# A change to a kernel

A Trainium2 kernel in raw Bass. Each change is traced through the code before it is run; then its result is given, and at the end why.

## The inputs

From the reference program:

~~~python
D_MODEL = 1024
BATCH = 1
SEQ = 512
DEPTH = 2
DEC_BATCH = 1
DEC_SEQ = 64
PAST_LEN = 512
CHUNK = 64
PLE_DIM = 256
HEAD_DIM = 64
NORM_EPS = 1e-6
NEG_BIG = -1e30
TINY = 1e-30
Q_BLOCK = 128
D_FF = 2816
MLA_HEADS = 6
MLA_Q_LORA = 256
MLA_KV_LORA = 128
MLA_NOPE = 64
MLA_ROPE = 32
MLA_V = 64
ROPE_BASE = 10000.0
SWA_HEADS = 6
SWA_KV_HEADS = 2
SWA_WINDOW = 128
SWA_WIN_CHUNKS = SWA_WINDOW // CHUNK
HG_HEADS = 4
HG_KEY = 64
HG_VAL = 64
MLA_IN = MLA_Q_LORA + MLA_KV_LORA + MLA_ROPE
SWA_IN = (SWA_HEADS + 2 * SWA_KV_HEADS) * HEAD_DIM
HG_IN = HG_HEADS * (2 * HG_KEY + 2 * HG_VAL)
D_IN = MLA_IN + SWA_IN + HG_IN
D_MIX = MLA_HEADS * MLA_V + SWA_HEADS * HEAD_DIM + HG_HEADS * HG_VAL
kernel_name = 'hybrid_mla_swa_hgrn2_streaming_step'
_drawn_inputs = setup_inputs
def setup_inputs(seed: int = 0) -> dict:
    key = jax.random.key(seed)
    ks = jax.random.split(key, 40)
    it = iter([ks[j] for j in range(40)])
    nrm = lambda shape, scale: jax.random.normal(next(it), shape, jnp.float32) * scale
    gain = lambda shape: 1.0 + 0.05 * jax.random.normal(next(it), shape, jnp.float32)
    return {
        'x_prompt': nrm((BATCH, SEQ, D_MODEL), 1.0),
        'x_sample': nrm((DEC_BATCH, DEC_SEQ, D_MODEL), 1.0),
        'p_prompt': nrm((DEPTH, BATCH, SEQ, PLE_DIM), 1.0),
        'p_sample': nrm((DEPTH, DEC_BATCH, DEC_SEQ, PLE_DIM), 1.0),
        'cache_mla_ckv': nrm((DEPTH, DEC_BATCH, PAST_LEN, MLA_KV_LORA), 1.0),
        'cache_mla_krope': nrm((DEPTH, DEC_BATCH, PAST_LEN, MLA_ROPE), 1.0),
        'cache_swa_k': nrm((DEPTH, DEC_BATCH, SWA_WINDOW, SWA_KV_HEADS, HEAD_DIM), 1.0),
        'cache_swa_v': nrm((DEPTH, DEC_BATCH, SWA_WINDOW, SWA_KV_HEADS, HEAD_DIM), 1.0),
        'state_hgrn': nrm((DEPTH, DEC_BATCH, HG_HEADS, HG_KEY, HG_VAL), 0.5),
        'ffn1_norm': gain((DEPTH, D_MODEL)),
        'ffn1_up': nrm((DEPTH, D_MODEL, 2 * D_FF), D_MODEL ** -0.5),
        'ffn1_down': nrm((DEPTH, D_FF, D_MODEL), D_FF ** -0.5),
        'mix_norm': gain((DEPTH, D_MODEL)),
        'w_in': nrm((DEPTH, D_MODEL, D_IN), D_MODEL ** -0.5),
        'mla_q_norm': gain((DEPTH, MLA_Q_LORA)),
        'mla_w_uq': nrm((DEPTH, MLA_Q_LORA, MLA_HEADS * (MLA_NOPE + MLA_ROPE)), MLA_Q_LORA ** -0.5),
        'mla_kv_norm': gain((DEPTH, MLA_KV_LORA)),
        'mla_w_ukv': nrm((DEPTH, MLA_KV_LORA, MLA_HEADS * (MLA_NOPE + MLA_V)), MLA_KV_LORA ** -0.5),
        'swa_sinks': nrm((DEPTH, SWA_HEADS), 0.5),
        'hg_lb_logits': nrm((DEPTH, HG_HEADS * HG_KEY), 0.5),
        'hg_out_norm': gain((DEPTH, HG_VAL)),
        'w_out': nrm((DEPTH, D_MIX, D_MODEL), D_MIX ** -0.5),
        'ffn2_norm': gain((DEPTH, D_MODEL)),
        'ffn2_up': nrm((DEPTH, D_MODEL, 2 * D_FF), D_MODEL ** -0.5),
        'ffn2_down': nrm((DEPTH, D_FF, D_MODEL), D_FF ** -0.5),
        'ple_norm': gain((DEPTH, D_MODEL)),
        'ple_gate': nrm((DEPTH, D_MODEL, D_MODEL), D_MODEL ** -0.5),
        'ple_proj': nrm((DEPTH, PLE_DIM, D_MODEL), PLE_DIM ** -0.5),
        'final_norm': gain((D_MODEL,)),
    }
def setup_inputs(seed=0):
    import zlib
    import numpy as np
    out = dict(_drawn_inputs(seed))
    spreads = {}
    factors = {'mla_q_norm': 8.0, 'swa_sinks': 8.0, 'hg_out_norm': 3.408, 'ple_norm': 4.861}
    for name, (base, spread) in spreads.items():
        noise = np.random.default_rng([zlib.crc32(name.encode()), seed]).standard_normal(out[name].shape)
        drawn = base * np.exp(spread * noise) if base else spread * noise
        out[name] = __import__('jax').numpy.asarray(drawn.astype(out[name].dtype))
    for name, factor in factors.items():
        out[name] = (out[name] * factor).astype(out[name].dtype)
    return out
~~~

## The kernel

This version passes the check below. Parts that the changes do not touch are left out, as marked.

~~~python
from contextlib import ExitStack
import numpy as np
import concourse.bass as bass
from concourse import mybir
F32 = mybir.dt.float32
F32R = mybir.dt.float32r
U8 = mybir.dt.uint8
ALU = mybir.AluOpType
ACT = mybir.ActivationFunctionType
AX = mybir.AxisListType
P = 128
DEPTH, D_MODEL, D_FF = 2, 1024, 2816
PROMPT, SAMPLE, PAST = 512, 64, 512
TOK = PROMPT + SAMPLE
HALF = TOK // 2
# ... lines 16 to 20 left out
MLA_SCALE = (NOPE + ROPE) ** -0.5
SWA_SCALE = 64 ** -0.5
# ... lines 23 to 30 left out
W_IN = ("f0", "f1", "q0", "q1", "i0", "i1", "ckv", "kr", "cq0", "cq1", "swk", "swv", "g0", "g1",
        "swq0", "swq1", "swq2", "spare")
BESIDE = {"ckv": ("V0", "V1"), "kr": ("K0", "K1"), "cq0": ("D0", "D1"), "cq1": ("L0", "L1"), "swk": ("L2", "L3"),
          "swv": ("L4", "L5"), "g0": ("L6", "L7"), "g1": ("H0", "L8"), "swq0": ("L9", "L10"),
          "swq1": ("L11", "L12"), "swq2": ("L13", "H1")}
# ... lines 36 to 43 left out
def plan():
    chunks, uses, last_use = {}, {}, []
    def use(name):
        uses[name] = len(uses)
    def chunk(name, *made):
# ... lines 49 to 51 left out
        last_use.append(len(uses) - 1)
# ... lines 53 to 61 left out
    for name in W_IN:
        if name == "spare":
            chunks[name] = len(chunks)
            last_use.append(len(uses) - 1)
# ... lines 66 to 74 left out
        if name == "g0":
            use("swv.turn")
# ... lines 77 to 79 left out
    for half in range(2):
        chunk(f"proj{half}", *(f"proj{half}.{m}" for m in range(4)))
        for m in range(4):
            chunk(f"gate{4 * half + m}")
            if half == 0 and m == 0:
                use("ple.norm")
    assert len(chunks) % W_SLOTS == 0
    return chunks, uses, last_use
CH, US, LAST = plan()
N_CH = len(CH)
# ... lines 90 to 96 stand in the diff
    pair, v = divmod(u, VARIANTS)
    return ("swa" if pair < 3 else "mla"), pair % 3, v
def unit_keys(u):
    kind, _, v = unit(u)
    if kind == "swa":
        return (128, 256, 256, 256, 192)[v]
    return (128, 256, 384, 512, PAST + SAMPLE)[v]
def unit_tiles(u):
    kind, _, v = unit(u)
    if kind == "swa":
        return ((0,), (0, 1), (1, 2), (2, 3), (4, 5))[v]
    return ((0,), (0, 1), (0, 1, 2), (0, 1, 2, 3), (4, 5, 6, 7, 8))[v]
def opens_mla_pair(u):
    return u < UNITS and u % VARIANTS == 0 and unit(u)[0] == "mla"
# ... lines 111 to 116 stand in the diff
        uses["s", u] = len(uses)
    return uses
X = score_uses()
S_USES = len(X) // 2
assert len(X) % 2 == 0
def out_tile(pair):
    return (pair + 3) % 6
class Event:
    def __init__(self, ctx, nc, name, per, seed=0):
        self.sem = ctx.enter_context(nc.semaphore(name))
        self.per, self.seed = per, seed
    def at(self, layer, count, more=0):
        return layer * self.per + (count + self.seed) + more
def hybrid_step(nc, x_t, p_t, w_all, uq, ukv, par_d, logits_d, cos_sin, ident_d, ones_d, head_ones_d, comb_d,
# ... lines 131 to 133 left out
    with ctx:
# ... lines 135 to 162 left out
        head_ones = place("head_ones", [P, P])
# ... lines 164 to 167 left out
        eps = place("eps", [P, 1])
# ... lines 169 to 187 left out
        S = place("S", [P, 2, N_HG + 2, 64])
# ... lines 189 to 197 left out
        tmp = place("tmp", [P, 2, TOK], at=hid_at)
# ... lines 199 to 229 left out
        ps = ctx.enter_context(nc.psum_tensor("ps", [P, 8, 512], F32))
        def slot(u):
            return ps[:, bank(u):bank(u) + 2, 0:HALF]
        def bank(u):
            return 2 * (u % (2 if beside_hgrn(u) else 4))
        def beside_hgrn(u):
            return US["ckv"] <= u <= US["swq2"]
        def hg_bank(name):
            return 4 + 2 * (STEPS.index(name) % 2)
        def hg_flat(name):
            b0 = hg_bank(name)
            return ps[:, b0:b0 + 2, :].rearrange("p a n -> p (a n)")
        def hg_chunks(b0, first, count):
            at = 64 * (first - 4 if first >= 4 else first)
            bank_no = b0 + (1 if first >= 4 else 0)
            return ps[:, bank_no, at:at + 64 * count]
        def blocks64(ap):
            return ap.rearrange("p (c t) -> p c t", t=HG_CHUNK)
        def halves(ap):
            return ap.rearrange("p (a n) -> p a n", a=2)
        def ev(name, per, seed=0):
            return Event(ctx, nc, name, per, seed)
# ... lines 252 to 255 left out
        drained = ev("drained", N_US, 4)
# ... lines 257 to 276 left out
        c_norm = ev("c_norm", 5)
# ... lines 278 to 287 left out
        V_ready = ev("V_ready", 2)
        kd_turned = ev("kd_turned", 2)
        kdT_ready = ev("kdT_ready", 2)
        half_made = ev("half_made", 18)
        dS_made = ev("dS_made", 2)
        S_ready = ev("S_ready", 2 * N_HG)
        lv_diff = ev("lv_diff", 24)
        lv_exp = ev("lv_exp", 12)
        lv_qk = ev("lv_qk", 24)
        A_made = ev("A_made", 14)
        A_taken = ev("A_taken", 14)
# ... lines 299 to 306 stand in the diff
        k_placed = ev("k_placed", 2)
        s_made = [ev(f"s_made{i}", S_USES) for i in range(2)]
        s_free = [ev(f"s_free{i}", 2 * S_USES, 2) for i in range(2)]
        scored = ev("scored", UNITS)
        bound_done = ev("bound_done", UNITS)
        exp_done = ev("exp_done", UNITS // 2)
        recip_done = ev("recip_done", UNITS)
        id_ready = ev("id_ready", UNITS)
        turned = ev("turned", UNITS)
        probT_ready = ev("probT_ready", UNITS)
        pv_done = ev("pv_done", UNITS)
# ... lines 318 to 327 left out
        out_flat = ps[:, 4:6, :].rearrange("p a n -> p (a n)")[:, 0:TOK]
        block = ctx.enter_context(nc.Block())
        def exp_wait(engine, layer, u):
            if unit(u)[0] == "swa":
                engine.wait_ge(exp_done.sem, exp_done.at(layer, u + 1))
            else:
                slot_wait(engine, layer, X["s", u])
        def slot_wait(engine, layer, x):
            engine.wait_ge(s_free[x % 2].sem, s_free[x % 2].at(layer, 2 * (x // 2 + 1)))
        def made_wait(engine, layer, x):
            engine.wait_ge(s_made[x % 2].sem, s_made[x % 2].at(layer, x // 2 + 1))
        def s_pair(x):
            return ps[:, 2 * (x % 2):2 * (x % 2) + 2, :]
        def s_flat(x):
            return s_pair(x).rearrange("p a n -> p (a n)")
        def by_itself(engine):
            engine.sem_inc(passed.sem, 1)
# ... lines 345 to 348 left out
        def _(sp):
# ... lines 350 to 356 left out
            with sp.Fori(0, DEPTH) as L:
# ... lines 358 to 368 left out
                sp.wait_ge(made.sem, made.at(L, US["swq2"] + 1))
# ... lines 370 to 374 left out
                sp.wait_ge(c_norm.sem, c_norm.at(L, 5))
# ... lines 376 to 378 left out
                sp.wait_ge(drained.sem, drained.at(L, US["swq2"] + 1))
# ... lines 380 to 388 left out
                by_itself(sp)
# ... lines 390 to 399 left out
        def _(act):
            act.dma_start(h[:, :, :], x_t).then_inc(x_in.sem, 16)
            act.dma_start(par[:, :], par_d[DEPTH]).then_inc(x_in.sem, 16)
            for dst, src in ((cs[:, :], cos_sin), (ident[:, :], ident_d), (ones[:, :], ones_d),
                             (head_ones[:, :], head_ones_d), (comb[:, :, :], comb_d), (dist[:, :], dist_d),
# ... lines 405 to 415 left out
            def root(layer, use, scale, out, k):
                act.wait_ge(made.sem, made.at(layer, US[use] + 1))
                act.activation(halves(out), slot(US[use]), ACT.Sqrt, bias=eps[:, 0:1], scale=scale) \
# ... lines 419 to 429 left out
            def ffn(L, f):
                for g, pairs in enumerate(FF_GROUPS):
                    c0, u0 = CH[f"{f}.{g}.up0"], US[f"{f}.{g}.up0"]
                    j0 = hid_before(f, g)
                    def two_pairs(i, c, u, tile, first):
                        for pr in range(2):
# ... lines 436 to 440 left out
                            act.wait_ge(drained.sem, drained.at(L, ug + 1, i * 4))
# ... lines 442 to 460 left out
                    for m in range(KD):
                        step(L, d0 + m)
                        act.wait_ge(drained.sem, drained.at(L, v0 + m + 1))
# ... lines 464 to 466 left out
            def mixer_inputs(L):
                for name in W_IN:
# ... lines 469 to 471 left out
                    if name == "q0":
                        act.wait_ge(drained.sem, drained.at(L, US["f1"] + 1))
                        act.activation(fx[:, :, :], fx[:, :, :], ACT.Exp, scale=-1.0).then_inc(f_exp.sem, 1)
                    if name == "i0":
                        act.wait_ge(drained.sem, drained.at(L, US["q1"] + 1))
# ... lines 477 to 492 left out
                    if name == "swq0":
                        head_out(L, 0)
                        act.wait_ge(drained.sem, drained.at(L, US["g1"] + 1))
# ... lines 496 to 498 left out
                    if name == "swv":
                        act.wait_ge(c_norm.sem, c_norm.at(L, 2))
# ... lines 501 to 505 left out
                act.wait_ge(O_out.sem, O_out.at(L, 4))
                act.activation(tmp[:, 0:2, :], hk[:, :, :], ACT.Square).then_inc(O_sq.sem, 1)
# ... lines 508 to 522 left out
            def head_out(L, j):
# ... lines 524 to 527 left out
                ins.then_inc(O_out.sem, 2)
            def project(L, pr):
                act_k, act_n, act_e, act_c, act_v = (X[i, pr] for i in "KNECV")
                values = mv[pr % 2]
                made_wait(act, L, act_k)
                act.activation(kT[0:64, 1, 0:1024], s_flat(act_k)[64:P, :], ACT.Copy) \
                   .then_inc(s_free[act_k % 2].sem, 1)
                made_wait(act, L, act_n)
                act.activation(halves(qT[0:64, 1, :]), s_pair(act_n)[64:P, :, 0:HALF], ACT.Copy) \
                   .then_inc(s_free[act_n % 2].sem, 1)
                made_wait(act, L, act_e)
                for a in range(2):
                    act.activation(kT[0:64, a, 1024:], s_pair(act_e)[64 * a:64 * a + 64, 0, 0:64], ACT.Copy)
                act.activation(values[0:64, 8, :], s_pair(act_e)[0:64, 1, 0:P], ACT.Copy) \
                   .then_inc(s_free[act_e % 2].sem, 2)
                made_wait(act, L, act_c)
                act.activation(halves(qT[64:96, 1, :]), s_pair(act_c)[96:P, :, 0:HALF], ACT.Copy) \
                   .then_inc(s_free[act_c % 2].sem, 1)
                made_wait(act, L, act_v)
                act.activation(values[:, 0:8, :].rearrange("p (a t) v -> p a (t v)", a=2), s_pair(act_v), ACT.Copy) \
                   .then_inc(s_free[act_v % 2].sem, 2)
            def softmax_exp(L, u):
                kind, pr, v = unit(u)
                b, x, nk = u % 2, X["s", u], unit_keys(u)
# ... lines 552 to 555 left out
                for a in range(1 if v == 4 else 2):
                    if kind == "swa":
                        ins = act.activation(prob[:, b, a, 0:nk + 1], score[:, b, a, 0:nk + 1], ACT.Exp,
                                             bias=stat[:, b, 2 + a:3 + a], scale=SWA_SCALE,
# ... lines 560 to 562 left out
                    elif v < 4:
                        act.activation(prob[:, b, a, 0:nk], s_pair(x)[:, a, 0:nk], ACT.Exp,
                                       bias=stat[:, b, 2 + a:3 + a], scale=MLA_SCALE,
                                       accum_out=stat[:, b, 4 + a:5 + a]).then_inc(s_free[x % 2].sem, 1)
                    else:
                        act.activation(flat[:, 0:nk], s_flat(x)[:, 0:nk], ACT.Exp, bias=stat[:, b, 2:3],
                                       scale=MLA_SCALE, accum_out=stat[:, b, 4:5]).then_inc(s_free[x % 2].sem, 2)
            def copy_t(L, u):
# ... lines 571 to 574 left out
                if v == 4:
                    act.activation(probT[0:64, u % 2, 1, 0:P], ps[0:64, 7, 0:P], ACT.Copy)
                    act.activation(probT[:, u % 2, 0, 0:P * (n - 1)], ps[:, 6, 0:P * (n - 1)], ACT.Copy) \
                       .then_inc(probT_ready.sem, 1)
                else:
                    act.activation(probT[:, u % 2, :, 0:P * n], ps[:, 6:8, 0:P * n], ACT.Copy) \
                       .then_inc(probT_ready.sem, 1)
            def outputs(L, pair):
                act.wait_ge(pv_done.sem, pv_done.at(L, VARIANTS * (pair + 1)))
                if pair == 3:
                    act.wait_ge(O_norm.sem, O_norm.at(L, 3))
                act.activation(hid_hi[:, out_tile(pair), :], out_flat, ACT.Copy).then_inc(att_hi.sem, 1)
# ... lines 587 to 596 stand in the diff
                    if u and u % VARIANTS == 0:
# ... lines 598 to 603 stand in the diff
                        softmax_exp(L, u + 3)
                    if u == HEAD_HI:
                        act.wait_ge(O_norm.sem, O_norm.at(L, 4))
                        act.activation(hid_hi[:, 6:8, :], hk[:, :, :], ACT.Copy).then_inc(O_hi.sem, 1)
                outputs(L, PAIRS - 1)
            with act.Fori(0, DEPTH) as L:
                ffn(L, "ffn1")
                mixer_inputs(L)
                attention(L)
                for m in range(KD):
                    step(L, CH[f"out{m}"])
                    act.wait_ge(drained.sem, drained.at(L, US[f"out{m}"] + 1))
# ... lines 616 to 618 left out
                for half in range(2):
                    step(L, CH[f"proj{half}"])
                    for m in range(4 * half, 4 * half + 4):
# ... lines 622 to 624 left out
                        act.wait_ge(drained.sem, drained.at(L, US[f"gate{m}"] + 1))
# ... lines 626 to 631 left out
            act.activation(halves(r[:, :]), slot(0), ACT.Sqrt, bias=eps[:, 0:1]).then_inc(root_done.sem, 1)
        @block.vector
        def _(dve):
            dve.memset(eps[:, :], EPS).then_inc(drained.sem, 4)
# ... lines 636 to 644 left out
            def inverse(layer, use, roots, out, early=None):
                dve.wait_ge(root_done.sem, root_done.at(layer, roots))
                if early is None:
                    dve.reciprocal(out, out).then_inc(drained.sem, 1)
                    dve.wait_ge(drained.sem, drained.at(layer, US[use] + 1))
# ... lines 650 to 652 left out
            def scaled(layer, u, out, more=0):
                dve.wait_ge(made.sem, made.at(layer, u + 1, more * 4))
                return dve.tensor_tensor(out, slot(u), halves(r[:, :]), ALU.mult)
# ... lines 656 to 683 left out
            def ffn(L, f):
                roots = 1 if f == "ffn1" else 5
                for g, pairs in enumerate(FF_GROUPS):
                    c0, u0 = CH[f"{f}.{g}.up0"], US[f"{f}.{g}.up0"]
                    j0 = hid_before(f, g)
                    def two_pairs(i, c, u, tile, first):
                        for pr in range(2):
# ... lines 691 to 695 left out
                            scaled(L, ug, halves(gate[:, pr, :]), i).then_inc(drained.sem, 1)
                            if not (first and pr == 0):
                                step(L, c + 2 * pr + 1, i)
                            scaled(L, ug + 1, halves(val[:, pr, :]), i) \
                                .then_inc(drained.sem, 2 if first and pr == 0 else 1)
                            j = j0 + tile + pr
                            dve.wait_ge(drained.sem, drained.at(L, ug + 2, i * 4))
# ... lines 703 to 717 left out
                    def down(m, q, i):
                        dve.wait_ge(made.sem, made.at(L, v0 + q + 1, i * 4))
                        dve.scalar_tensor_tensor(halves(h[:, m, :]), slot(v0 + q), 0.5, halves(h[:, m, :]),
                                                 ALU.mult, ALU.add).then_inc(drained.sem, 1)
# ... lines 722 to 768 left out
            def mixer_inputs(L):
                for name in W_IN:
# ... lines 771 to 789 left out
                    if name == "f1":
                        inverse(L, "mix.norm", 2, r[:, :], 2)
                        for j in range(2):
                            scaled(L, US[f"f{j}"], halves(fx[:, j, :])).then_inc(drained.sem, 1 + j)
                        continue
                    u = US[name]
                    if name[0] in "qgi":
                        dst = {"q": hq, "g": hg, "i": vT}[name[0]][:, int(name[1]), :]
                        scaled(L, u, halves(dst)).then_inc(drained.sem, 1)
                        if name == "g0":
                            turned_values(L)
                    elif name == "swv":
                        scaled(L, u, halves(swvT[:, :])).then_inc(drained.sem, 1)
                    elif name == "ckv":
                        to_parts(L, u, ckv, PROMPT + PAST)
                    elif name == "kr":
                        scaled(L, u, halves(kr[:, :])).then_inc(drained.sem, 1)
                        dve.wait_ge(drained.sem, drained.at(L, u + 1))
                        dve.tensor_tensor(kr[:, :], kr[:, :], cs[:, :], ALU.mult).then_inc(c_raw.sem, 1)
                    elif name in ("cq0", "cq1"):
                        scaled(L, u, halves(cq[:, int(name[2]), :])).then_inc(drained.sem, 1)
                    elif name == "swk":
                        inverse(L, "ckv.norm", 3, c_root[:, :])
                        for lo, hi, to in ((0, PROMPT, 0), (PROMPT, TOK, PROMPT + PAST)):
                            dve.scalar_tensor_tensor(ckv[:, to:to + hi - lo], ckv[:, to:to + hi - lo],
                                                     par[:, PAR["kv_norm"]:PAR["kv_norm"] + 1],
                                                     c_root[:, lo:hi], ALU.mult, ALU.mult).then_inc(c_norm.sem, 1)
                        to_parts(L, u, swk, PROMPT + 128)
                        dve.wait_ge(made.sem, made.at(L, US["kr.sum"] + 1))
                        dve.tensor_copy(halves(krs[64:96, :]),
                                        ps[64:96, bank(US["kr.sum"]):bank(US["kr.sum"]) + 2, 0:HALF]) \
                           .then_inc(drained.sem, 1)
                        inverse(L, "cq.norm", 4, c_root[:, :])
                        for j in range(2):
                            dve.scalar_tensor_tensor(cq[:, j, :], cq[:, j, :],
                                                     par[:, PAR["q_norm"] + j:PAR["q_norm"] + j + 1],
                                                     c_root[:, :], ALU.mult, ALU.mult).then_inc(c_norm.sem, 1)
                    else:
                        scaled(L, u, halves(swq[:, int(name[3]), :])).then_inc(drained.sem, 1)
                dve.tensor_scalar(sink8[:, :], par[:, PAR["sink"]:PAR["sink"] + 6], 1 / SWA_SCALE, None, ALU.mult) \
                   .then_inc(c_norm.sem, 1)
                take(L, 2 * LEVELS - 1)
            def to_parts(L, u, dst, sample_at):
                dve.wait_ge(made.sem, made.at(L, u + 1))
                dve.tensor_tensor(dst[:, 0:HALF], ps[:, bank(u), 0:HALF], r[:, 0:HALF], ALU.mult)
                dve.tensor_tensor(dst[:, HALF:PROMPT], ps[:, bank(u) + 1, 0:PROMPT - HALF],
                                  r[:, HALF:PROMPT], ALU.mult)
                dve.tensor_tensor(dst[:, sample_at:sample_at + SAMPLE], ps[:, bank(u) + 1, PROMPT - HALF:HALF],
                                  r[:, PROMPT:], ALU.mult).then_inc(drained.sem, 1)
            def turned_values(L):
                u = US["swv.turn"]
                dve.wait_ge(made.sem, made.at(L, u + 1))
                dve.tensor_copy(swv[:, 0:4, :], ps[:, bank(u), :].rearrange("p (b k) -> p b k", b=4))
                dve.tensor_copy(swv[0:64, 5, :], ps[0:64, bank(u) + 1, 0:P]).then_inc(drained.sem, 1)
# ... lines 844 to 891 left out
            def take(L, n):
                j, lv = divmod(n, LEVELS)
                dve.wait_ge(A_made.sem, A_made.at(L, n + 1))
                b0 = hg_bank(f"L{n}")
                if lv:
                    dve.wait_ge(A_taken.sem, A_taken.at(L, n))
                    by_itself(dve)
                for first, count in ((0, 4), (4, 5)):
                    src, dst = blocks64(hg_chunks(b0, first, count)), A[:, j, first:first + count, :]
                    if lv == 0:
                        ins = dve.tensor_tensor(dst, src, diag[:, :].unsqueeze(1).to_broadcast([P, count, HG_CHUNK]),
                                                ALU.mult)
                    else:
                        ins = dve.copy_predicated(dst, mask[:, lv - 1, :].unsqueeze(1)
                                                  .to_broadcast([P, count, HG_CHUNK]), src)
                ins.then_inc(A_taken.sem, 1)
            def head_norm(L, u):
# ... lines 909 to 915 stand in the diff
                    dve.scalar_tensor_tensor(flat(hk[:, :, :]), flat(hk[:, :, :]),
                                             par[:, PAR["hg_out"]:PAR["hg_out"] + 1], flat(tmp[:, :, :]),
                                             ALU.mult, ALU.mult).then_inc(O_norm.sem, 1)
                if u == HEAD_NORM[3]:
                    dve.wait_ge(O_norm.sem, O_norm.at(L, 3))
                    dve.tensor_tensor(hk[:, :, :], hk[:, :, :], hg[:, :, :], ALU.mult).then_inc(O_norm.sem, 1)
                if u == HEAD_HI + 1:
                    dve.wait_ge(O_hi.sem, O_hi.at(L, 1))
                    dve.tensor_tensor(hid_lo[:, 6:8, :], hk[:, :, :], hid_hi[:, 6:8, :].bitcast(F32),
                                      ALU.subtract).then_inc(O_lo.sem, 1)
            def project(L, pr):
                rot, dve_k, dve_n, dve_c = (X[i, pr] for i in "RKNC")
                made_wait(dve, L, rot)
                dve.tensor_tensor(halves(tq[:, :]), s_pair(rot)[:, :, 0:HALF], halves(cs[:, :]), ALU.mult) \
                   .then_inc(s_free[rot % 2].sem, 2)
                made_wait(dve, L, dve_k)
                dve.tensor_copy(kT[0:64, 0, 0:1024], s_flat(dve_k)[0:64, :]).then_inc(s_free[dve_k % 2].sem, 1)
                made_wait(dve, L, dve_n)
                dve.tensor_copy(halves(qT[0:64, 0, :]), s_pair(dve_n)[0:64, :, 0:HALF]) \
                   .then_inc(s_free[dve_n % 2].sem, 1)
                made_wait(dve, L, dve_c)
                dve.tensor_copy(halves(qT[64:96, 0, :]), s_pair(dve_c)[64:96, :, 0:HALF]) \
                   .then_inc(s_free[dve_c % 2].sem, 1)
            def bound(L, u):
                kind, pr, v = unit(u)
                b, x, nk = u % 2, X["s", u], unit_keys(u)
                made_wait(dve, L, x)
                if kind == "swa":
                    for a in range(2):
# ... lines 945 to 955 left out
                        dve.scalar_tensor_tensor(score[rows, b, at, 0:nk], dist[rows, k0:k0 + nk],
                                                 -slope / SWA_SCALE, s_pair(x)[rows, a, 0:nk],
                                                 ALU.mult, ALU.add).then_inc(s_free[x % 2].sem, 1)
                    slot_wait(dve, L, x)
# ... lines 960 to 962 left out
                else:
                    n, src = 2, s_pair(x)[:, :, 0:nk]
                dve.reduce_max(stat[:, b, 0:n], src, AX.X).then_inc(scored.sem, 1)
# ... lines 966 to 968 left out
            def invert(L, u):
                b, n = u % 2, 1 if unit(u)[2] == 4 else 2
                exp_wait(dve, L, u)
                dve.reciprocal(stat[:, b, 6:6 + n], stat[:, b, 4:4 + n]).then_inc(recip_done.sem, 1)
                if u >= 2:
                    dve.wait_ge(turned.sem, turned.at(L, u - 1))
                dve.wait_ge(recip_done.sem, recip_done.at(L, u + 1))
                dve.tensor_tensor(scaled_id[:, b, 0:n, :], ident[:, :].unsqueeze(1).to_broadcast([P, n, P]),
                                  stat[:, b, 6:6 + n].unsqueeze(2).to_broadcast([P, n, P]), ALU.mult) \
                   .then_inc(id_ready.sem, 1)
            def outputs(L, pair):
                dve.wait_ge(att_hi.sem, att_hi.at(L, pair + 1))
# ... lines 981 to 986 stand in the diff
                invert(L, 1)
                bound(L, 2)
                for u in range(UNITS):
                    if u and u % VARIANTS == 0:
# ... lines 991 to 1000 stand in the diff
                ffn(L, "ffn1")
                mixer_inputs(L)
                attention(L)
                for m in range(KD):
                    step(L, CH[f"out{m}"])
                    u = US[f"out{m}"]
                    dve.wait_ge(made.sem, made.at(L, u + 1))
                    dve.tensor_tensor(halves(h[:, m, :]), slot(u), halves(h[:, m, :]), ALU.add) \
                       .then_inc(drained.sem, 1)
                    if m:
# ... lines 1011 to 1016 left out
                for half in range(2):
                    step(L, CH[f"proj{half}"])
                    for m in range(4):
                        u = US[f"proj{half}.{m}"]
                        dve.wait_ge(made.sem, made.at(L, u + 1))
                        dve.tensor_copy(halves(pp[:, m, :]), slot(u)).then_inc(drained.sem, 1)
                    for m in range(4 * half, 4 * half + 4):
# ... lines 1024 to 1028 left out
                        scaled(L, u, halves(gate[:, m % 2, :])).then_inc(drained.sem, 1 + last)
# ... lines 1030 to 1044 left out
        def _(pool):
# ... lines 1046 to 1062 left out
            with pool.Fori(0, DEPTH) as L:
                squares(L, 0, lambda t: pool.wait_ge(drained.sem, drained.at(L, US[f"ffn1.2.down{t}"] + 1)),
                        "ffn1.norm")
                pool.wait_ge(made.sem, made.at(L, US["mix.norm"] + 1))
                pool.wait_ge(drained.sem, drained.at(L, US["ckv"] + 1))
# ... lines 1068 to 1070 left out
                for j, dst in enumerate((sq, cq1_sq)):
                    pool.wait_ge(drained.sem, drained.at(L, US[f"cq{j}"] + 1))
                    pool.tensor_tensor(dst[:, :], cq[:, j, :], cq[:, j, :], ALU.mult).then_inc(c_sq.sem, 1)
                pool.wait_ge(drained.sem, drained.at(L, US["swq2"] + 1))
                by_itself(pool)
# ... lines 1076 to 1079 left out
                squares(L, 1, lambda t: pool.wait_ge(drained.sem, drained.at(L, US[f"out{t}"] + 1)), "cq.norm")
                squares(L, 2, lambda t: pool.wait_ge(drained.sem, drained.at(L, US[f"ffn2.2.down{t}"] + 1)),
# ... lines 1082 to 1084 left out
        def _(pe):
            pe.sem_inc(made.sem, made.seed)
            for parity in range(2):
                pe.sem_inc(s_free[parity].sem, 2)
# ... lines 1089 to 1091 left out
            def free(layer, u, more=0):
                slots = 2 if beside_hgrn(u) else 4
                pe.wait_ge(drained.sem, drained.at(layer, u + 1 - slots, more * 4))
            def dense(n, u, src_hi, src_lo, kts, w_at=lambda k: k * P, wait=None):
                s = n % W_SLOTS
                for k in kts:
# ... lines 1098 to 1100 left out
                    for i, (w, m) in enumerate(((wh, src_hi), (wh, src_lo), (wl, src_hi))):
                        for c in range(2):
                            ins = pe.matmul(ps[:, bank(u) + c, 0:HALF], w, m[:, k, c * HALF:(c + 1) * HALF],
                                            start=(k == kts[0] and i == 0), stop=(k == kts[-1] and i == 2))
                return ins
            def norm(layer, use, acc_count):
# ... lines 1107 to 1109 left out
                for c in range(2):
                    ins = pe.matmul(ps[:, bank(u) + c, 0:HALF], ones[:, :], acc[:, c * HALF:(c + 1) * HALF],
# ... lines 1112 to 1144 left out
            def mixer_inputs(L):
                for name in W_IN:
# ... lines 1147 to 1158 left out
                    if name == "swk":
# ... lines 1160 to 1162 left out
                        for c in range(2):
                            ins = pe.matmul(ps[0:96, bank(u) + c, 0:HALF], comb[0:64, 0, 0:96],
                                            kr[0:64, c * HALF:(c + 1) * HALF], start=True, stop=True)
                        ins.then_inc(made.sem, 1)
                        small_sum(L, "cq.norm", [sq[:, :], cq1_sq[:, :]], ones[:, :], c_sq.at(L, 4))
                    if name == "g0":
                        u = US["swv.turn"]
                        free(L, u)
                        pe.wait_ge(drained.sem, drained.at(L, US["swv"] + 1))
                        by_itself(pe)
# ... lines 1173 to 1175 left out
            def turn_blocks(src, b0):
                for b, (t0, tn) in enumerate(BLOCKS):
                    ins = pe.transpose(ps[0:tn, b0 + b // 4, P * (b % 4):P * (b % 4) + P], src[:, t0:t0 + tn],
                                       ident[:, :])
                return ins
            def small_sum(L, use, srcs, lhs, count):
# ... lines 1182 to 1184 left out
                for i, src in enumerate(srcs):
                    for c in range(2):
                        ins = pe.matmul(ps[:, bank(u) + c, 0:HALF], lhs, src[:, c * HALF:(c + 1) * HALF],
                                        start=(i == 0), stop=(i == len(srcs) - 1))
                ins.then_inc(made.sem, 1)
            def hgrn(L, name):
                kind, n = name[0], int(name[1:])
                b0 = hg_bank(name)
                if kind == "V":
                    pe.wait_ge(drained.sem, drained.at(L, US["i1"] + 1))
                    by_itself(pe)
                    turn_blocks(vT[:, n, :], b0).then_inc(V_turned.sem, 1)
                if kind == "K":
                    pe.wait_ge(V_ready.sem, V_ready.at(L, n + 1))
                    pe.wait_ge(kd_ready.sem, kd_ready.at(L, 1))
                    turn_blocks(kd[:, n, :], b0).then_inc(kd_turned.sem, 1)
                if kind == "D":
                    pe.wait_ge(kdT_ready.sem, kdT_ready.at(L, n + 1))
                    by_itself(pe)
# ... lines 1204 to 1209 stand in the diff
                    by_half(L, 9 * n + 8, lambda a, rows, c: heads(n, b0, rows, c)).then_inc(O_made.sem, 1)
            def by_half(L, at, half):
                for step_no in range(2):
                    parts = [range(0, 4), range(4, N_HG)]
                    if step_no:
                        parts.reverse()
                        pe.wait_ge(half_made.sem, half_made.at(L, half_count(at)))
                        by_itself(pe)
                    for i in range(5):
                        for a in range(2):
# ... lines 1220 to 1228 left out
            def hg_out(b0, rows, c):
                return hg_chunks(b0, c, 1)[rows, :]
            def state_parts(j, b0, rows, c):
                return pe.matmul(hg_out(b0, rows, c), kdT[rows, j, c, :], V[rows, j, c, :], start=True, stop=True)
            def level(L, n, b0):
# ... lines 1234 to 1241 left out
                elif n == LEVELS + 2:
                    pe.wait_ge(O_out.sem, O_out.at(L, 2))
                else:
                    pe.wait_ge(A_taken.sem, A_taken.at(L, n if n == LEVELS + 1 else n - 1))
                by_itself(pe)
                def half(a, rows, c):
                    t = slice(64 * c, 64 * c + 64)
                    return pe.matmul(hg_out(b0, rows, c), k[rows, t], q[rows, t], start=True, stop=True)
                by_half(L, 9 * j + 1 + lv, half).then_inc(A_made.sem, 1)
            def heads(j, b0, rows, c):
                out = hg_out(b0, rows, c)
                ins = pe.matmul(out, V[rows, j, c, :], A[rows, j, c, :], start=True, stop=(c == 0))
                if c:
                    state = S[rows, j, c - 1 if c < N_HG - 1 else S_SAMPLE, :]
                    ins = pe.matmul(out, state, qG[rows, j, 64 * c:64 * c + 64], start=False, stop=True)
                return ins
# ... lines 1258 to 1267 stand in the diff
            def project(L, pr):
                if pr == 0:
                    pe.wait_ge(k_placed.sem, k_placed.at(L, 2))
                    pe.wait_ge(late_in.sem, late_in.at(L, late_in.per))
                wk, wv = ukv_w[:, pr, 0:P], ukv_w[:, pr, P:2 * P]
                def query(x, cols):
                    b0 = take_slot(L, x)
                    for k in range(2):
                        for c in range(2):
                            ins = pe.matmul(ps[:, b0 + c, 0:HALF], uq_w[:, k, pr, cols],
                                            cq[:, k, c * HALF:(c + 1) * HALF], start=(k == 0), stop=(k == 1))
                    ins.then_inc(s_made[x % 2].sem, 1)
                query(X["R", pr], slice(0, P))
                x = X["K", pr]
                b0 = take_slot(L, x)
                for c in range(2):
                    ins = pe.matmul(ps[:, b0 + c, :], wk, ckv[:, 512 * c:512 * c + 512], start=True, stop=True)
                ins.then_inc(s_made[x % 2].sem, 1)
                query(X["N", pr], slice(P, 2 * P))
                x = X["E", pr]
                b0 = take_slot(L, x)
                pe.matmul(ps[:, b0, 0:64], wk, ckv[:, 1024:], start=True, stop=True)
                pe.matmul(ps[0:64, b0 + 1, 0:P], ckv[:, 1024:], wv, start=True, stop=True) \
                    .then_inc(s_made[x % 2].sem, 1)
                x = X["C", pr]
                b0 = take_slot(L, x)
                for c in range(2):
                    ins = pe.matmul(ps[:, b0 + c, 0:HALF], comb[:, 1, :], tq[:, c * HALF:(c + 1) * HALF],
                                    start=True, stop=True)
                ins.then_inc(s_made[x % 2].sem, 1)
                x = X["V", pr]
                b0 = take_slot(L, x)
                for t in range(8):
                    ins = pe.matmul(ps[:, b0 + t // 4, 128 * (t % 4):128 * (t % 4) + 128],
                                    ckv[:, 128 * t:128 * t + 128], wv, start=True, stop=True)
                ins.then_inc(s_made[x % 2].sem, 1)
            def scores(L, u):
                kind, pr, v = unit(u)
                x, nk = X["s", u], unit_keys(u)
                t0, nq = BLOCKS[v]
                b0 = take_slot(L, x)
                by_itself(pe)
                for a in range(2):
                    if kind == "swa":
                        rows = slice(64 * a, 64 * a + 64)
                        k0 = (0, 0, 128, 256, 512)[v]
                        q, keys = swq[rows, pr, t0:t0 + nq], swk[rows, k0:k0 + nk]
                        to = slice(64 * a, 64 * a + 64) if v == 4 else slice(0, P)
                        ins = pe.matmul(ps[to, b0 + a, 0:nk], q, keys, start=True, stop=True)
                        continue
                    q = qT[0:100, a, t0:t0 + nq]
                    if v < 4:
                        ins = pe.matmul(ps[:, b0 + a, 0:nk], q, kT[0:100, a, 0:nk], start=True, stop=True)
                        continue
                    to = slice(64 * a, 64 * a + 64)
                    pe.matmul(ps[to, b0, 0:512], q, kT[0:100, a, PROMPT:PROMPT + 512], start=True, stop=True)
                    ins = pe.matmul(ps[to, b0 + 1, 0:nk - 512], q, kT[0:100, a, PROMPT + 512:PROMPT + nk],
                                    start=True, stop=True)
                ins.then_inc(s_made[x % 2].sem, 1)
# ... lines 1327 to 1332 stand in the diff
                flat = prob[:, u % 2, :, :].rearrange("p a n -> p (a n)")
                for i in range(len(tiles)):
                    if v == 4:
                        last = i == len(tiles) - 1
                        kn = 64 if last else P
                        to = ps[0:64, 7, 0:P] if last else ps[:, 6, P * i:P * i + P]
                        ins = pe.matmul(to, flat[:, P * i:P * i + kn], scaled_id[:, u % 2, 0, :], start=True, stop=True)
                        continue
                    for a in range(2):
                        ins = pe.matmul(ps[:, 6 + a, P * i:P * i + P], prob[:, u % 2, a, P * i:P * i + P],
                                        scaled_id[:, u % 2, a, :], start=True, stop=True)
                ins.then_inc(turned.sem, 1)
            def weigh(L, u):
# ... lines 1346 to 1349 left out
                by_itself(pe)
                tiles = unit_tiles(u)
                for i, t in enumerate(tiles):
                    last = i == len(tiles) - 1
                    kn = 64 if v == 4 and last else P
                    for a in range(2):
                        rows = slice(64 * a, 64 * a + 64)
                        values = (swv if kind == "swa" else mv[pr % 2])[0:kn, t, rows]
                        if v == 4:
                            src = probT[0:kn, u % 2, 1 if last else 0, (0 if last else P * i) + 64 * a:
                                        (0 if last else P * i) + 64 * a + 64]
                            to = ps[rows, 5, 0:64]
                        else:
                            src, to = probT[:, u % 2, a, P * i:P * i + P], ps[rows, 4, P * v:P * v + P]
# ... lines 1364 to 1385 stand in the diff
                ffn(L, "ffn1")
                mixer_inputs(L)
                attention(L)
                mixed = (3, 4, 5, 6, 7, 0, 1, 2)
                assert US["out0"] % 4 != 2
                def split(k):
                    if k == mixed[0]:
                        pe.wait_ge(att_lo.sem, att_lo.at(L, PAIRS - 1))
                        pe.wait_ge(O_lo.sem, O_lo.at(L, 1))
                    if k == mixed[-1]:
# ... lines 1396 to 1417 left out
            pe.wait_ge(drained.sem, DEPTH * N_US + 1)
            for c in range(2):
                ins = pe.matmul(ps[:, c, 0:HALF], ones[:, :], acc[:, c * HALF:(c + 1) * HALF],
# ... lines 1421 to 1468 left out
def _constants():
# ... lines 1470 to 1479 left out
    head_ones = np.kron(np.eye(2), np.full((64, 64), 1 / 64)).astype(np.float32)
# ... lines 1481 to 1494 left out
    return dict(cos_sin=cos_sin, ident_d=np.eye(P, dtype=np.float32),
                ones_d=np.full((P, P), 1 / D_MODEL, np.float32), head_ones_d=head_ones, comb_d=comb,
# ... lines 1497 to 1558 left out
~~~

## The check

Each version is built for the chip and then run in the instruction-level simulator with its race detector on. The run must end, and the outputs must be finite and agree with the reference within bounds. A version can fail by a data race, a semaphore race, a deadlock, NaN or inf, wrong values, a read of memory that it has not written, or a refusal by the build. The simulator fills memory that was never written with NaN and refuses most reads of bytes that still belong to an earlier tile. The race detector takes semaphore waits and drains, with what follows from them, as order. Queue order serves between TensorE's matmuls and transposes, except in the row-tile case below; on another engine it does not order a compute instruction's write after an earlier compute instruction's read, whatever the distance. It also counts as data races, when nothing orders them, two engines on one PSUM bank and 32-partition quadrant, reads included; two matmuls from different row tiles of one tiling mode into one bank and quadrant; and two Pool instructions in which different Q7 cores both read or both write the same 16 partitions, the cores being counted from each operand's start partition. A wait on an engine's compute instruction covers its earlier compute instructions. Most reads of SBUF or PSUM bytes last written under another tensor's name are refused, padding included.

## Change 1, to the kernel above

~~~diff
--- before.py
+++ after.py
@@ -90,7 +90,7 @@
 PAD_US = -len(US) % 4
 N_US = len(US) + PAD_US
 PAIRS, VARIANTS = 6, 5
-HEAD_NORM, HEAD_HI = (15, 16, 18, 19), 21
+MEAN_SQUARES, HEAD_NORM, HEAD_HI = 8, (15, 16, 18, 19), 21
 UNITS = PAIRS * VARIANTS
 PIECES = ("R", "K", "N", "E", "C", "V")
 def unit(u):
@@ -111,6 +111,9 @@
 def score_uses():
     uses = {}
     for u in range(UNITS):
+        if u == MEAN_SQUARES + 3:
+            for j in range(2):
+                uses["M", j] = len(uses)
         if opens_mla_pair(u):
             for piece in PIECES:
                 uses[piece, unit(u)[1]] = len(uses)
@@ -299,8 +302,6 @@
         O_made = ev("O_made", 2)
         O_out = ev("O_out", 4)
         O_sq = ev("O_sq", 1)
-        O_ms = ev("O_ms", 1)
-        O_root = ev("O_root", 2)
         O_norm = ev("O_norm", 4)
         O_hi = ev("O_hi", 1)
         O_lo = ev("O_lo", 1)
@@ -587,10 +588,6 @@
             def attention(L):
                 softmax_exp(L, 0)
                 softmax_exp(L, 1)
-                act.wait_ge(O_ms.sem, O_ms.at(L, 1))
-                for j in range(2):
-                    act.activation(halves(tmp[:, j, :]), ps[:, 4 + 2 * j:6 + 2 * j, 0:HALF], ACT.Sqrt,
-                                   bias=eps[:, 0:1]).then_inc(O_root.sem, 1)
                 copy_t(L, 0)
                 softmax_exp(L, 2)
                 for u in range(UNITS):
@@ -598,6 +595,12 @@
                         outputs(L, u // VARIANTS - 1)
                     if u + 1 < UNITS:
                         copy_t(L, u + 1)
+                    if u == MEAN_SQUARES:
+                        for j in range(2):
+                            x = X["M", j]
+                            made_wait(act, L, x)
+                            act.activation(halves(tmp[:, j, :]), s_pair(x)[:, :, 0:HALF], ACT.Sqrt,
+                                           bias=eps[:, 0:1]).then_inc(s_free[x % 2].sem, 2)
                     if opens_mla_pair(u + 3):
                         project(L, unit(u + 3)[1])
                     if u + 3 < UNITS:
@@ -909,7 +912,7 @@
                 flat = lambda t: t.rearrange("p a n -> p (a n)")
                 if u in HEAD_NORM[0:2]:
                     j = HEAD_NORM.index(u)
-                    dve.wait_ge(O_root.sem, O_root.at(L, j + 1))
+                    slot_wait(dve, L, X["M", j])
                     dve.reciprocal(tmp[:, j, :], tmp[:, j, :]).then_inc(O_norm.sem, 1)
                 if u == HEAD_NORM[2]:
                     dve.wait_ge(O_norm.sem, O_norm.at(L, 2))
@@ -981,6 +984,7 @@
                 dve.tensor_tensor(hid_lo[:, out_tile(pair), :], out_flat,
                                   hid_hi[:, out_tile(pair), :].bitcast(F32), ALU.subtract).then_inc(att_lo.sem, 1)
             def attention(L):
+                dve.wait_ge(c_norm.sem, c_norm.at(L, 5))
                 bound(L, 0)
                 bound(L, 1)
                 invert(L, 0)
@@ -991,10 +995,10 @@
                         outputs(L, u // VARIANTS - 1)
                     if opens_mla_pair(u + 3):
                         project(L, unit(u + 3)[1])
+                    if u + 2 < UNITS:
+                        invert(L, u + 2)
                     if u + 3 < UNITS:
                         bound(L, u + 3)
-                    if u + 2 < UNITS:
-                        invert(L, u + 2)
                     head_norm(L, u)
                 outputs(L, PAIRS - 1)
             with dve.Fori(0, DEPTH) as L:
@@ -1204,6 +1208,11 @@
                     by_half(L, 9 * n, lambda a, rows, c: state_parts(n, b0, rows, c)).then_inc(dS_made.sem, 1)
                 if kind == "L":
                     level(L, n, b0)
+                if name == "H1":
+                    pe.wait_ge(drained.sem, drained.at(L, US["swq2"] + 1))
+                    by_itself(pe)
+                    scores(L, 0)
+                    scores(L, 1)
                 if kind == "H":
                     pe.wait_ge(A_taken.sem, A_taken.at(L, LEVELS * (n + 1)))
                     by_itself(pe)
@@ -1258,10 +1267,12 @@
             def mean_squares(L):
                 pe.wait_ge(O_sq.sem, O_sq.at(L, 1))
                 for j in range(2):
+                    x = X["M", j]
+                    b0 = take_slot(L, x)
                     for c in range(2):
-                        ins = pe.matmul(ps[:, 4 + 2 * j + c, 0:HALF], head_ones[:, :],
+                        ins = pe.matmul(ps[:, b0 + c, 0:HALF], head_ones[:, :],
                                         tmp[:, j, c * HALF:(c + 1) * HALF], start=True, stop=True)
-                ins.then_inc(O_ms.sem, 1)
+                    ins.then_inc(s_made[x % 2].sem, 1)
             def take_slot(L, x):
                 pe.wait_ge(s_free[x % 2].sem, s_free[x % 2].at(L, 2 * (x // 2)))
                 return 2 * (x % 2)
@@ -1327,6 +1338,8 @@
             def turn(L, u):
                 v, tiles = unit(u)[2], unit_tiles(u)
                 pe.wait_ge(id_ready.sem, id_ready.at(L, u + 1))
+                if u == 0:
+                    pe.wait_ge(O_out.sem, O_out.at(L, 4))
                 if u:
                     pe.wait_ge(probT_ready.sem, probT_ready.at(L, u))
                 by_itself(pe)
@@ -1364,22 +1377,20 @@
                         ins = pe.matmul(to, values, src, start=(i == 0), stop=last)
                 ins.then_inc(pv_done.sem, 1)
             def attention(L):
-                pe.wait_ge(drained.sem, drained.at(L, US["swq2"] + 1))
-                by_itself(pe)
-                scores(L, 0)
-                scores(L, 1)
-                mean_squares(L)
-                pe.wait_ge(O_root.sem, O_root.at(L, 2))
-                by_itself(pe)
+                scores(L, 2)
                 turn(L, 0)
-                scores(L, 2)
                 for u in range(UNITS):
-                    if u + 1 < UNITS:
+                    opens = opens_mla_pair(u + 3) or u == MEAN_SQUARES
+                    if opens and u + 1 < UNITS:
                         turn(L, u + 1)
+                    if u == MEAN_SQUARES:
+                        mean_squares(L)
                     if opens_mla_pair(u + 3):
                         project(L, unit(u + 3)[1])
                     if u + 3 < UNITS:
                         scores(L, u + 3)
+                    if not opens and u + 1 < UNITS:
+                        turn(L, u + 1)
                     weigh(L, u)
             pe.wait_ge(const_in.sem, 16 * 9)
             with pe.Fori(0, DEPTH) as L:
~~~

### Trace

1. The hunks in order.
 - Constants: `MEAN_SQUARES` = 8.
 - `score_uses`: two uses `M`, 0 and 1, before unit 11.
 - Events: `O_ms`, `O_root` removed.
 - ACT: the square roots move from the start of attention to trip 8. They read a score slot and increment `s_free` by 2.
 - DVE: `head_norm` waits by `slot_wait`; `attention` starts with `c_norm` 5; `invert` goes before `bound`.
 - PE: scores 0 and 1 move into `hgrn` at H1; `mean_squares` takes score slots (banks 0-3, formerly 4-7); `turn(0)` waits `O_out` 4; scores and turn swap in ordinary trips.

2. Counts. There were 30 + 18 = 48 uses; now there are 50, so `S_USES` = 25 and each parity has 25 uses. Units 0-10 take x = 0-10, M0 = 11, M1 = 12, unit 11 = 13, unit 14 = 16, R..V of the first MLA pair = 17-22, unit 15 = 23. PE issues scores(10) in trip 7, M0, M1 and scores(11) in trip 8, project and scores(15) in trip 12: the same order. `s_free` has per = 50 and seed 2. Each use must add 2: the `M` root adds 2 by itself, and an SWA bound adds 1 for each head. Layer 1 starts at 52, which is 2 + 25·2. `s_made` gets one increment per use; `ins.then_inc(s_made...)` now sits inside the j loop. The counts agree.

3. Can increments of different uses meet one `s_free` wait? `take_slot` holds use x until both halves of x-2 are back, so the value passes each target by one use only. DVE's `slot_wait(dve, L, X["M", j])` at units 15 and 16 targets seed + 2·6 = 14 on parity 1 and seed + 2·7 = 16 on parity 0, reached only by the roots (layer 0). Later increments leave a `wait_ge` true. No ambiguity.

4. `tmp`. ACT squares into it after `O_out` 4 and increments `O_sq`; PE waits `O_sq` and reads tmp[:, j] in trip 8; ACT overwrites tmp[:, j] after `made_wait` on that j, which covers the matmuls reading it; DVE inverts it after the root's `s_free`. Its last reader is still at unit 18, and tile 0 of `hid_hi` is written for pair 3 after `O_norm` 3. The lifetime has not grown at its end.

5. PSUM at the start of attention. In the order V0..D1, L0..L7, H0, L8..L13, H1, H1 has index 21, hence banks 6-7, and L13 has 20, hence banks 4-5. Does `turn(0)` overwrite H1's result in bank 6? Line `pe.wait_ge(O_out.sem, O_out.at(L, 4))` waits for ACT's `head_out(L, 1)`, two increments of 2. Does `weigh(0)` meet L13's data in bank 4? H1 waits `A_taken` 14, so DVE has taken L13. Scores 0 and 1 use banks 0-3, whose projection slots are returned by `drained` at swq2 + 1. The heads write banks 6-7, so they share nothing with them. M0 and M1 follow scores 9 and 10 in the same banks only after DVE has read those.

6. Scores before the heads: does H1 hang on `drained` of swq2? This needs `made` of swq2 issued earlier on PE. The call of `hgrn` stands in left-out lines, so its place is not printed. DVE does `scaled(swq2)` before `take(L, 2 * LEVELS - 1)`, so this drain does not need L13's take, and nothing printed makes it need H1. The take then satisfies H1's `A_taken` 14. No cycle on the printed lines.

7. What did the old position cover? `scores(0)` used to follow `A_taken` 14, which is after the `sink8` write; DVE's reads of `sink8` in `bound` leaned on it. Now `dve.wait_ge(c_norm.sem, c_norm.at(L, 5))` covers the write: 2 + 2 + 1 increments. The Trainium skill's Vector page warns that a same-engine read after write needs a semaphore, and here it has one. `bound(0)` may now write `score` and `stat` while heads still run; whether `score` shares bytes with an HGRN buffer is in left-out placements. ACT's prob writes come after its own `O_out` 4 wait, and `scaled_id` follows exp, so those are still behind the heads.

8. Ordering loop, first trips. PE: scores 2, turn 0, scores 3, turn 1, weigh 0. ACT: exp 0, exp 1, copy 0, exp 2, copy 1, exp 3. DVE: bound 0, bound 1, invert 0, invert 1, bound 2, invert 2, bound 3. invert(2) needs exp 2, which needs copy 0, hence turn 0, hence invert 0 and `O_out`: all earlier. It also waits turned 1, turn 0. scores(3) needs x = 1 freed by bound(1). No cycle.

9. Trip 8. PE: turn 9, M0, M1, scores 11, weigh 8. turn(9) needs invert(9), DVE trip 7. M0 needs unit 9 freed (DVE trip 6), M1 unit 10 (trip 7). ACT copies 9 and then does the roots; since turn 9 precedes, ACT reaches them, and scores(11) gets M0's slot. Had turn come after scores, ACT would have stood at copy 9 while PE waited for M0's slot; `opens` closes that.

10. Trips 12, 17, 22. At 17: turn 18 precedes project; ACT's copy 18 is met, then its project. DVE's project precedes invert 19, whose exp ran in ACT trip 16. exp(19) needs copy 17, hence turn 17, which PE issues in trip 16 after scores(19); that needs exp(17) from ACT trip 14. Last trips 27-29 have no scores: turn 28, weigh 27; turn 29, weigh 28; weigh 29, as before.

11. Buffer reuse under the swap. bound(u+3) overwrites score[(u+1)%2], read by exp(u+1); invert(u+1) already waited for it. exp(u+3) overwrites prob read by turn(u+1); copy_t(u+1) waits `turned` first. Its accumulator stat columns were read by invert(u+1), which precedes bound(u+3). scaled_id is guarded by `turned` in `invert`.

12. Weighing. The riskiest access is `turn(0)` into banks 6-7, closed by `O_out` 4; next is the early `bound(0)`, closed for `sink8` by `c_norm` 5. The unprinted call of H1 and the placement of `score` remain as doubt. The forecast is that the version passes.

Verdict before the run: it passes the check (chance of passing: 77 in 100).

### Result

The version passed the check. It also gave the right result on a Trainium2 chip.

## Why change 1 passed

A near version failed with a data race:

~~~text
RaceCondition: Single-core race (core 0)
READ(sink8_75) without proper synchronization with prior op WRITE(sink8_75) which is DVE instruction #386, but this READ is only synchronized with DVE instructions through #384.
Prior Instruction I-3369 : DVE TensorScalarPtr out=[dt.float32@sink8_75_set:[[6, 128], [1, 6]]] in=[dt.float32@par_60_set+36:[[42, 128], [1, 6]], 8] op0=AluOpType.mult reverse0=False op1=AluOpType.bypass reverse1=False apply_transpose=False is_tensor_scalar_addr=False is_scalar_tensor_tensor=False is_tensor_tensor_scan=False negate_second_output=False  update:S[c_norm]++1
[cut]
~~~

From that version to this one:

~~~diff
--- before.py
+++ after.py
@@ -985,4 +985,5 @@
                                   hid_hi[:, out_tile(pair), :].bitcast(F32), ALU.subtract).then_inc(att_lo.sem, 1)
             def attention(L):
+                dve.wait_ge(c_norm.sem, c_norm.at(L, 5))
                 bound(L, 0)
                 bound(L, 1)
@@ -1380,10 +1381,10 @@
                 turn(L, 0)
                 for u in range(UNITS):
-                    opens = opens_mla_pair(u + 3)
+                    opens = opens_mla_pair(u + 3) or u == MEAN_SQUARES
                     if opens and u + 1 < UNITS:
                         turn(L, u + 1)
                     if u == MEAN_SQUARES:
                         mean_squares(L)
-                    if opens:
+                    if opens_mla_pair(u + 3):
                         project(L, unit(u + 3)[1])
                     if u + 3 < UNITS:
~~~

The easiest thing to break was the DVE's own `sink8` dependency. The write ends `mixer_inputs`: `dve.tensor_scalar(sink8[:, :], ...)` increments `c_norm`, then `take(L, 2 * LEVELS - 1)` increments `A_taken`. Before change 1, PE issued `scores(L, 0)` after H1's `A_taken` wait for 14, so `made_wait` in `bound` carried that order back to DVE.

Change 1 puts the scores ahead of that wait, behind `drained` of swq2, which precedes the `sink8` write. The near version lacks the `c_norm` wait, and its message fits: the READ is synchronized through #384, the WRITE is #386 and updates `c_norm`. The reader is cut; likely it is in `bound`.

`dve.wait_ge(c_norm.sem, c_norm.at(L, 5))` closes it: 2 + 2 + 1 increments, the last from the write. The message shows the missing order, and the Trainium skill's Vector page warns of this case; the deciding rule is the race detector's: a same-engine read after write on the DVE needs a semaphore wait or an explicit drain, or what follows from them. That page also says one intervening DVE op removed its measured staleness, and `take` lies between, so chip harm in the near version is unclear, not run.

The near version also has `opens = opens_mla_pair(u + 3)`, so trip 8 would issue `scores(11)` before `turn(9)`: ACT stands at `copy_t(9)` before M0's root, PE at M0's slot. That likely hangs; the message shown reports only the race, so the hang is inferred from the code. The passing `or u == MEAN_SQUARES` closes it.

The trace in hindsight. The forecast was right. Step 7 decided it: it names the lost `A_taken` 14 cover and counts `c_norm` to 5. Step 9 also found the trip-8 cycle that `opens` closes. Recounted: 48 + 2 = 50 uses, 25 per parity, M0 at x = 11 and M1 at 12, `slot_wait` targets 14 and 16, H1 at index 21 in banks 6-7.

Step 12 ranked `turn(0)` above the `sink8` wait, which the near run shows to matter. Left-out lines carried part of step 4 (placements), step 5 (`STEPS`), step 6 (the call of `hgrn`), step 7 (the `sink8` reads) and step 11 (the wait in `copy_t`). The pass settles the doubts on H1's call and `score`'s placement for the simulator; the chip run gave the right result.

To carry over. When a producer is issued earlier, ahead of a cross-engine wait, list the consumer's same-engine pairs on the same bytes (a write after a read as well as a read after a write) that leaned on that wait, and check that each is still ordered by a wait or an explicit drain, or by what follows from them.
